# A change to a kernel

A Trainium2 kernel in raw Bass. Each change is traced through the code before it is run; then its result is given, and at the end why.

## The inputs

From the reference program:

~~~python
D_MODEL = 1024
BATCH = 1
SEQ = 512
DEPTH = 1
N_META = 16
BLOCK = 128
PAD = BLOCK - N_META
CHUNK = 64
HG_HEADS = D_MODEL // 128
HG_DK = 128
HG_DV = 128
HG_KDIM = HG_HEADS * HG_DK
HG_WIDTH = HG_HEADS * HG_DV
DA_HEADS = D_MODEL // 128
DA_D = 64
DA_WIDTH = DA_HEADS * 2 * DA_D
ROPE_DIM = DA_D // 4
ROPE_THETA = 500000.0
EPS = 1e-6
PROJ_SIZES = (HG_KDIM, HG_KDIM, HG_WIDTH, HG_WIDTH,
              DA_WIDTH, DA_WIDTH, DA_WIDTH, DA_WIDTH, D_MODEL, D_MODEL)
PROJ_WIDTH = sum(PROJ_SIZES)
kernel_name = "hgrn2_diffattn_gated_hybrid"
_drawn_inputs = setup_inputs
def setup_inputs(seed: int = 0) -> dict:
    key = jax.random.key(seed)
    ks = jax.random.split(key, 14)
    f32 = jnp.float32
    nrm = lambda k, shape, s: jax.random.normal(k, shape, f32) * s
    return {
        "x": nrm(ks[0], (BATCH, SEQ, D_MODEL), 1.0),
        "meta_tokens": nrm(ks[1], (N_META, D_MODEL), 1.0),
        "norm_g": 1.0 + nrm(ks[2], (DEPTH, D_MODEL), 0.02),
        "w_in": nrm(ks[3], (DEPTH, D_MODEL, PROJ_WIDTH), D_MODEL ** -0.5),
        "hg_lb_logits": nrm(ks[4], (DEPTH + 1, HG_KDIM), 0.5),
        "hg_norm_g": 1.0 + nrm(ks[5], (DEPTH, HG_DV), 0.02),
        "da_lambda": nrm(ks[6], (DEPTH, 4, DA_D), 0.1),
        "da_norm_g": 1.0 + nrm(ks[7], (DEPTH, 2 * DA_D), 0.02),
        "w_branch_a": nrm(ks[8], (DEPTH, HG_WIDTH, D_MODEL), HG_WIDTH ** -0.5),
        "w_branch_b": nrm(ks[9], (DEPTH, DA_WIDTH, D_MODEL), DA_WIDTH ** -0.5),
        "w_out": nrm(ks[10], (DEPTH, D_MODEL, D_MODEL), D_MODEL ** -0.5),
        "final_g": 1.0 + nrm(ks[11], (D_MODEL,), 0.02),
    }
def setup_inputs(seed=0):
    import zlib
    import numpy as np
    out = dict(_drawn_inputs(seed))
    spreads = {}
    factors = {'norm_g': 3.44, 'hg_norm_g': 8.0, 'da_norm_g': 8.0, 'final_g': 2.827}
    for name, (base, spread) in spreads.items():
        noise = np.random.default_rng([zlib.crc32(name.encode()), seed]).standard_normal(out[name].shape)
        drawn = base * np.exp(spread * noise) if base else spread * noise
        out[name] = __import__('jax').numpy.asarray(drawn.astype(out[name].dtype))
    for name, factor in factors.items():
        out[name] = (out[name] * factor).astype(out[name].dtype)
    return out
~~~

## The kernel

This version passes the check below. Parts that the changes do not touch are left out, as marked.

~~~python
import numpy as np
import concourse.bass as bass
from concourse import mybir
F32 = mybir.dt.float32
F32R = mybir.dt.float32r
BF16 = mybir.dt.bfloat16
U8 = mybir.dt.uint8
ALU = mybir.AluOpType
ACT = mybir.ActivationFunctionType
AX = mybir.AxisListType
P = 128
D = 1024
SEQ = 512
META = 16
TOK = META + SEQ
KT = D // P
HEADS = D // P
CH = SEQ // P
NT = CH + 1
EPS = 1e-6
LAM_INIT = 0.2
DA_D = 64
SCALE = DA_D ** -0.5
ROPE_DIM = DA_D // 4
ROPE_THETA = 500000.0
NEG = -1e30
HUGE = 3e38
LEVELS = [1 << i for i in range(7)]
X_ORDER = (0, 1, CH, 2, 3)
HQ, HF, HI, HZ, AQ, AK, AV, AZ, GA, GB = (i * D for i in range(10))
UNIT = 1024
SLOTS = 4
RAW = 2
SECTIONS = 8
COLS = (HF, HQ, AK, AQ, HI, HZ, AV, AZ)
AHEAD = 4
T0 = SECTIONS * HEADS
T_UNITS = 4 * KT
O0 = T0 + T_UNITS
ALL_UNITS = O0 + 8
HG_STEPS = ["l1", "l2", "l4", "l8", "l16", "l32", "l64", "keys", "values", "sums", "out", "turn"]
AT_STEPS = ["s0", "s1", "values", "t0", "s2", "a0", "t1", "a1", "t2", "s3", "a2", "t3", "a3", "turn"]
HG, AT = len(HG_STEPS), len(AT_STEPS)
HG_AT = dict(zip(HG_STEPS, (3, 8, 11, 14, 17, 20, 23, 26, 30, 33, 36, 41)))
AT_AT = dict(zip(AT_STEPS, (23, 23, 30, 33, 33, 36, 38, 41, 43, 45, 47, 52, 54, 60)))
# ... lines 46 to 67 left out
def build(nc, x, meta_tokens, norm_g, w_in, lb_logits, hg_norm_g, da_lambda, da_norm_g,
# ... lines 69 to 71 left out
    w_in = w_in.rearrange("l (k p) n -> p (l k) n", p=P)
    w_branch_a = w_branch_a.rearrange("l (k p) n -> p (l k) n", p=P)
    w_branch_b = w_branch_b.rearrange("l (k p) n -> p (l k) n", p=P)
    w_out = w_out.rearrange("l (k p) n -> p (l k) n", p=P)
    def at(name, shape, dt, offset):
        size = int(np.prod(shape[1:])) * {BF16: 2, U8: 1}.get(dt, 4)
        return nc.alloc_sbuf_tensor_at(name, shape, dt, offset=offset), offset + (size + 31) // 32 * 32
# ... lines 79 to 81 left out
    w_raw, o = at("w_raw", [P, RAW, UNIT], F32, o)
    w_hi, o = at("w_hi", [P, SLOTS, UNIT], F32R, o)
    w_lo, o = at("w_lo", [P, SLOTS, UNIT], F32R, o)
# ... lines 85 to 112 left out
    on, o = at("on", [P, CH, P], F32, o)
# ... lines 114 to 142 left out
    def cols(n):
        taken[0] += n
        return small[:, taken[0] - n:taken[0]]
# ... lines 146 to 151 left out
    ps = nc.alloc_psum_tensor("ps", [P, 8, 512], F32)
    def bank(i):
        return ps[:, i, :]
    B_HG, B_S, B_T, B_A = 3, 4, 6, 7
    PAIR = ps[:, 0:2, 0:TOK // 2]
    def level_bank(e):
        return B_S + 1 if e in (2, 4) else B_HG
    sem = nc.alloc_semaphore
    ident_in, norm_in, meta_in, rows_ready, tables_in = (sem(n) for n in (
        "ident_in", "norm_in", "meta_in", "rows_ready", "tables_in"))
    x_loaded = [sem(f"x_loaded{i}") for i in range(CH)]
    xres_loaded, stored = sem("xres_loaded"), sem("stored")
    w_loaded = [sem(f"w_loaded{i}") for i in range(RAW)]
    slot_free = sem("slot_free")
    hi_ready, lo_ready, w_used = sem("hi_ready"), sem("lo_ready"), sem("w_used")
    v_pre, a_pre, g_pre, pe_pre = sem("v_pre"), sem("a_pre"), sem("g_pre"), sem("pe_pre")
    u_ready_hi, u_ready_lo = sem("u_ready_hi"), sem("u_ready_lo")
    x_squared, x_ms, x_rstd, x_normed, x_turned = (sem(n) for n in (
        "x_squared", "x_ms", "x_rstd", "x_normed", "x_turned"))
    sec_taken = sem("sec_taken")
    dve_own = sem("dve_own")
# ... lines 173 to 177 left out
    o_squared, ms_ready, rstd_ready, on_ready, og_ready, oghi_ready, oglo_ready = (sem(n) for n in (
        "o_squared", "ms_ready", "rstd_ready", "on_ready", "og_ready", "oghi_ready", "oglo_ready"))
# ... lines 180 to 184 left out
    o_done, o_taken, o_sq, o_half, o_gained, o_ms, o_rstd, y_left, y_right = (sem(n) for n in (
        "o_done", "o_taken", "o_sq", "o_half", "o_gained", "o_ms", "o_rstd", "y_left", "y_right"))
    def convert_hi(act, u, slot, loads):
        act.wait_ge(w_loaded[slot % RAW], 16 * loads)
        if not isinstance(u, int) or u >= SLOTS:
            act.wait_ge(w_used, u - SLOTS + 1)
        act.activation(w_hi[:, slot, :], w_raw[:, slot % RAW, :], ACT.Copy).then_inc(hi_ready, 1)
    def convert_lo(eng, u, slot):
        eng.wait_ge(hi_ready, u + 1)
        eng.tensor_tensor(w_lo[:, slot, :], w_raw[:, slot % RAW, :], w_hi[:, slot, :].bitcast(F32),
                          ALU.subtract).then_inc(lo_ready, 1)
    def walk(t, at_e, *dims):
        return bass.AP(t.tensor, t.offset + at_e, [list(t.ap[0])] + [list(d) for d in dims])
    HALF = SEQ // 2
    def backwards(a, k):
        return walk(a[:, k, :], META + HALF + P - 1, (P, CH // 2), (-1, P))
    def first_half(t, m):
        return walk(t, 0, (HALF + m, 2), (2 * m, HALF // (2 * m)), (1, m))
    def second_half(t, m):
        return walk(t, m, (HALF - m, 2), (2 * m, HALF // (2 * m)), (1, m))
    def hg(h, step):
        return HG * (h + 1) + HG_STEPS.index(step) + 1
    def atn(h, step):
        return AT * (h + 1) + AT_STEPS.index(step) + 1
    def s_from(b):
        return n_keys(0) if b == 1 else 0
    def n_keys(b):
        return META + (b + 1) * P
    block = nc.Block()
    with block:
        @block.sync
        def _(sp):
            def load(u, slot, src):
                if not isinstance(u, int):
                    sp.wait_ge(lo_ready, u - RAW + 1)
                    sp.sem_inc(slot_free, 1)
                elif u >= RAW:
                    sp.wait_ge(lo_ready, u - RAW + 1)
                slot = slot % RAW
                sp.dma_start(w_raw[:, slot, :].rearrange("p (k n) -> p k n", k=src.shape[1]), src) \
                    .then_inc(w_loaded[slot], 16)
            def section(h, s, u, slot):
                load(u, slot, w_in[:, :, bass.ds(h * P + COLS[s], P)])
            for i in range(CH):
                sp.dma_start(x_in[:, i, :], x[i * P:(i + 1) * P, :]).then_inc(x_loaded[i], 16)
                if i == 1:
                    section(0, 0, 0, 0)
            section(0, 1, 1, 1)
            sp.dma_start(rows_in[0:2 * HEADS, :], lb_logits.rearrange("r (h p) -> (r h) p", p=P)) \
                .then_inc(rows_ready, 16)
            sp.dma_start(rows_in[2 * HEADS:2 * HEADS + 1, :], hg_norm_g).then_inc(rows_ready, 16)
            sp.dma_start(rows_in[2 * HEADS + 1:2 * HEADS + 2, :], da_norm_g).then_inc(rows_ready, 16)
            sp.dma_start(lam_in[:, :, :].rearrange("p r d -> p (r d)"),
                         da_lambda.rearrange("l r d -> l (r d)").to_broadcast([P, 4 * DA_D])) \
                .then_inc(tables_in, 16)
            sp.dma_start(masks[:, :, :, :], c_masks.rearrange("p e r i t -> p e r (i t)")).then_inc(tables_in, 16)
            sp.dma_start(rope[:, :, :], c_rope).then_inc(tables_in, 16)
            sp.dma_start(bias[:, :], c_bias).then_inc(tables_in, 16)
            section(0, 2, 2, 2)
            section(0, 3, 3, 3)
            with sp.Fori(0, HEADS - 1) as h:
                for p in range(SECTIONS):
                    section(h if p < 4 else h + 1, (p + 4) % 8, SECTIONS * h + AHEAD + p, p % 4)
            for p in range(SECTIONS - AHEAD):
                section(HEADS - 1, AHEAD + p, T0 - 4 + p, p)
            for d in range(2):
                for j, col in enumerate((GA, GB)):
                    load(T0 + 2 * d + j, 2 * d + j, w_in[:, :, col + d * P:col + (d + 1) * P])
            for d in range(2):
                for j, w in enumerate((w_branch_a, w_branch_b)):
                    load(T0 + 4 + 2 * d + j, 2 * d + j, w[:, :, d * P:(d + 1) * P])
            with sp.Fori(0, KT // 2 - 1) as i:
                for dd in range(2):
                    u = T0 + 8 + 8 * i + 4 * dd
                    at_d = i * (2 * P) + (2 + dd) * P
                    load(u, 0, w_in[:, :, bass.ds(at_d + GA, P)])
                    load(u + 1, 1, w_in[:, :, bass.ds(at_d + GB, P)])
                    load(u + 2, 2, w_branch_a[:, :, bass.ds(at_d, P)])
                    load(u + 3, 3, w_branch_b[:, :, bass.ds(at_d, P)])
            for c in range(4):
                load(O0 + c, c, w_out[:, 2 * c:2 * c + 2, 0:512])
            sp.wait_ge(w_used, O0 - 2)
            for i in range(CH):
                sp.dma_start(x_res[:, i, :], x[i * P:(i + 1) * P, :]).then_inc(xres_loaded, 16)
            sp.dma_start(g_fin[:, :], final_g.rearrange("(a n) -> a n", a=1).to_broadcast([P, D])) \
                .then_inc(xres_loaded, 16)
            for c in range(4):
                load(O0 + 4 + c, c, w_out[:, 2 * c:2 * c + 2, 512:1024])
            for i in range(CH):
                for half, ready in enumerate((y_left, y_right)):
                    sp.wait_ge(ready, i + 1)
                    sp.dma_start(out[i * P:(i + 1) * P, 512 * half:512 * (half + 1)],
                                 y_out[:, i, 512 * half:512 * (half + 1)]).then_inc(stored, 16)
            sp.wait_ge(stored, 16 * 2 * CH)
        @block.gpsimd
        def _(pool):
            pool.memset(half_neg, -0.5).then_inc(g_pre, 1)
            for tail in (pT[:, CH, :], v_b[:, CH, :], v_a[:, CH, :], k_tok[:, CH - 1, :]):
                pool.memset(tail, 0.0).then_inc(g_pre, 1)
            pool.wait_ge(g_pre, 1)
            for n, i in enumerate(X_ORDER):
                m = P if i < CH else META
                pool.wait_ge(x_ms, n + 1)
                pool.tensor_tensor(rstd[0:m, i:i + 1], ms[0:m, i:i + 1], half_neg[0:m, 0:1], ALU.pow) \
                    .then_inc(x_rstd, 1)
            with pool.Fori(0, 2 * HEADS) as b:
                pool.wait_ge(ms_ready, b + 1)
                pool.tensor_tensor(rstd[:, 0:CH], ms[:, 0:CH], half_neg[:, 0:CH], ALU.pow).then_inc(rstd_ready, 1)
            for t in range(CH):
                pool.wait_ge(o_ms, t + 1)
                pool.tensor_tensor(rstd[:, t:t + 1], ms[:, t:t + 1], half_neg[:, 0:1], ALU.pow).then_inc(o_rstd, 1)
        @block.tensor
        def _(pe):
            def three(dst, w, rhs, start, stop):
                pe.matmul(dst, w[0], rhs[0], start=start, stop=False, skip_group_check=True)
                pe.matmul(dst, w[0], rhs[1], start=False, stop=False, skip_group_check=True)
                return pe.matmul(dst, w[1], rhs[0], start=False, stop=stop, skip_group_check=True)
# ... lines 302 to 316 left out
            def recurrent_out(s, b):
                if s == 1:
                    t = bank(2)[:, b * HALF:(b + 1) * HALF]
                else:
                    t = ps[:, b, b * META:META + HALF]
                return t.rearrange("p (c t) -> p c t", t=P) if b else t
            def recurrent_in(s, b, k):
                if b:
                    return tuple(backwards(a, k) for a in (uT_hi, uT_lo))
                return tuple(a[:, k, META if s == 1 else 0:META + HALF] for a in (uT_hi, uT_lo))
            def groups(n, s, slot, ks):
                if ks[0] == 0:
                    pe.wait_ge(lo_ready, n + 1)
                    if not isinstance(n, int) or n >= 2:
                        pe.wait_ge(sec_taken, n - 1)
# ... lines 332 to 346 left out
            def merge_gate(i, ks):
                n = T0 + i
                if ks[0] == 0:
                    pe.wait_ge(lo_ready, n + 1)
                    pe.wait_ge(sec_taken, n - 1)
                for k in ks:
                    w = tuple(a[:, i, k * P:(k + 1) * P] for a in (w_hi, w_lo))
                    rhs = tuple(a[:, k, META:TOK] for a in (uT_hi, uT_lo))
                    last = three(bank(0 if i % 2 == 0 else 2), w, rhs, k == 0, k == KT - 1)
                if ks[-1] == KT - 1:
                    last.then_inc(w_used, 1)
            def half_section(s, half):
                pe.wait_ge(lo_ready, s + 1)
                pe.wait_ge(u_ready_lo, (3, NT)[half])
                for k in range(KT):
                    last = three(recurrent_out(s, half), tuple(a[:, s, k * P:(k + 1) * P] for a in (w_hi, w_lo)),
                                 recurrent_in(s, half, k), k == 0, k == KT - 1)
                if half == 1:
                    last.then_inc(w_used, 1)
# ... lines 366 to 380 left out
            def level(h, e):
# ... lines 382 to 393 left out
                if e == 7:
                    pe.wait_ge(sec_taken, SECTIONS * h + 5)
                    pe.transpose(dst[0:META, 256:256 + P], vT_a[:, 0:META], ident[:, :])
                m = LEVELS[e - 1]
# ... lines 398 to 403 left out
            def keys_token_major(h):
                pe.wait_ge(lvl_ready, 7 * h + 7)
                pe.wait_ge(lvl_taken, 7 * h + 7)
                for c in range(CH - 1):
                    pe.transpose(bank(B_HG)[:, c * P:(c + 1) * P],
                                 kk[:, META + c * P:META + (c + 1) * P], ident[:, :])
                pe.transpose(bank(B_HG)[0:META, (CH - 1) * P:], kk[:, 0:META], ident[:, :]).then_inc(hg_done, 1)
            def values_token_major(vT, b, done):
                for c in range(CH):
                    mm = pe.transpose(bank(b)[:, c * P:(c + 1) * P],
                                      vT[:, META + c * P:META + (c + 1) * P], ident[:, :])
                mm.then_inc(done, 1)
            def state_sums(h):
                pe.wait_ge(va_ready, h + 1)
                g = bank(B_HG)
                for c in range(CH - 1):
                    pe.matmul(g[:, (c + 1) * P:(c + 2) * P], k_tok[:, c, :], v_a[:, c, :], start=True, stop=True)
                pe.matmul(g[:, 0:P], k_tok[:, CH - 1, :], v_a[:, CH, :], start=True, stop=True) \
                    .then_inc(hg_done, 1)
            def outputs(h):
                pe.wait_ge(st_ready, h + 1)
                for c in range(CH):
                    dst = bank(B_HG)[:, c * P:(c + 1) * P]
                    pe.matmul(dst, aa[:, c, :], v_a[:, c, :], start=True, stop=False)
                    mm = pe.matmul(dst, qq[:, c * P:(c + 1) * P], st[:, c, :], start=False, stop=True)
                mm.then_inc(hg_done, 1)
            def turn(h, branch, b, done):
                pe.wait_ge(on_ready, 2 * h + 1 + branch)
                for c in range(CH):
                    dst = bank(b)[:, c * P:(c + 1) * P]
                    mm = pe.transpose(dst[:, ::-1] if branch == 0 and c >= CH // 2 else dst, on[:, c, :], ident[:, :])
                mm.then_inc(done, 1)
            def scores(h, b):
                if b == 0:
# ... lines 438 to 447 left out
                def meta(comp):
                    return pe.matmul(bank(B_T)[:, comp * META:(comp + 1) * META], qT[half[comp], q_b],
                                     kT[half[comp], 0:META], start=True, stop=True)
# ... lines 451 to 474 left out
            def attend(h, b):
                pe.wait_ge(pT_ready, 4 * h + b + 1)
                dst = bank(B_A)[:, b * P:(b + 1) * P]
                for j in range(b + 1):
                    pe.matmul(dst, pT[:, j, :], v_b[:, j, :], start=(j == 0), stop=False)
                pe.matmul(dst, pT[:, CH, :], v_b[:, CH, :], start=False, stop=True) \
                    .then_inc(at_done, 1)
            def head(h, last):
                for t in range(SECTIONS * KT):
# ... lines 484 to 496 left out
                    if t == AT_AT["values"]:
                        pe.wait_ge(sec_taken, SECTIONS * h + 7)
                        pe.wait_ge(og_ready, 2 * h + 2)
                        values_token_major(vT_b, B_T, at_done)
# ... lines 501 to 520 left out
            head(HEADS - 1, True)
            def product(u, slot, rhs, dst):
                pe.wait_ge(lo_ready, u + 1)
                for k in range(KT):
                    w = tuple(a[:, slot, k * P:(k + 1) * P] for a in (w_hi, w_lo))
                    last = three(dst, w, tuple(a[:, k, :] for a in rhs), k == 0, k == KT - 1)
                last.then_inc(w_used, 1)
            u_x = tuple(a[:, :, META:TOK] for a in (uT_hi, uT_lo))
            branches = (oa_hi, oa_lo), (ob_hi, ob_lo)
            pe.wait_ge(oglo_ready, 2 * HEADS - 1)
            for d in range(2):
                for j in range(2):
                    if (d, j) == (0, 1):
                        pe.wait_ge(oglo_ready, 2 * HEADS)
                        pe.wait_ge(sec_taken, T0 + 4)
                    product(T0 + 4 + 2 * d + j, 2 * d + j, branches[j], bank(4 + 2 * d + j))
# ... lines 537 to 546 left out
            def project(j, c, t):
                for k in range(2):
                    mt = tuple(a[:, 2 * c + k, t * P:(t + 1) * P] for a in (m_hi, m_lo))
                    ws = tuple(a[:, c, 512 * k:512 * (k + 1)] for a in (w_hi, w_lo))
                    last = three(bank(4 * j + t), mt, ws, c == 0 and k == 0, c == 3 and k == 1)
                return last
# ... lines 553 to 568 left out
        def _(act):
# ... lines 570 to 580 left out
            def square_x(n):
                i = X_ORDER[n]
                m = P if i < CH else META
                act.wait_ge(*((x_loaded[i], 16) if i < CH else (meta_in, 16)))
                if n > 0:
                    act.wait_ge(x_squared, n)
                act.activation(x_sq[0:m, :], x_in[0:m, i, :], ACT.Square, accum_out=ss[0:m, i:i + 1]) \
                    .then_inc(x_squared, 1)
            def turned_x(n):
                i = X_ORDER[n]
                act.wait_ge(x_turned, n + 1)
                if i == CH:
                    act.activation(uT_hi[:, :, 0:META], bank(3)[:, 0:KT * META].rearrange("p (k t) -> p k t", k=KT),
                                   ACT.Copy).then_inc(u_ready_hi, 1)
                    return
                for g in range(2):
                    ins = act.activation(uT_hi[:, 4 * g:4 * g + 4, META + i * P:META + (i + 1) * P],
                                         bank(4 + 2 * (i % 2) + g).rearrange("p (k t) -> p k t", k=4), ACT.Copy)
                ins.then_inc(u_ready_hi, 1)
# ... lines 600 to 617 left out
            def take(h, s):
# ... lines 619 to 639 left out
                elif s == 6:
                    act.wait_ge(at_done, atn(h - 1, "t0"))
                    act.activation(pair(vT_b[:, :]), PAIR, ACT.Copy).then_inc(sec_taken, 1)
                else:
                    act.wait_ge(gate_ready, 2 * h + (2 if s == 5 else 3))
                    act.activation(th_z[:, :], bank(2), ACT.Tanh, scale=0.5)
                    gate, gain = (gate_a, gain_a) if s == 5 else (gate_b, gain_b)
                    act.activation(gate[:, :], bank(2), ACT.Copy, scale=gain).then_inc(sec_taken, 1)
            act.wait_ge(g_pre, 5)
            for n in range(AHEAD):
                if n > 0:
                    take(0, n - 1)
                convert_hi(act, n + 3, (n + 3) % SLOTS, (n + 3) // RAW + 1)
            def square(h, branch, b, done, step):
                act.wait_ge(done, step)
                act.activation(sq[:, :, :].rearrange("p c d -> p (c d)"), bank(b), ACT.Square) \
                    .then_inc(o_squared, 1)
            def exps(h, b):
                act.wait_ge(nb_ready, 4 * h + b + 1)
                n = n_keys(b)
                for comp in range(2):
                    e, at_nb = (e1, e2)[comp][:, b % 2, 0:n], 2 * (b % 2) + comp
                    act.activation(e, e, ACT.Exp, bias=nb[:, at_nb:at_nb + 1], scale=-1.0,
                                   accum_out=(l_1, l_2)[comp][:, b:b + 1]).then_inc(exp_done, 1)
            def probs_out(h, b):
                act.wait_ge(at_done, atn(h, f"t{b}"))
                if b == 0:
                    act.activation(v_b[0:META, CH, :], bank(B_T)[0:META, 256:256 + P], ACT.Copy)
                act.activation(pT[:, 0:b + 1, :].rearrange("p j q -> p (j q)"), bank(B_T)[:, 0:(b + 1) * P], ACT.Copy)
                act.activation(pT[0:META, CH, :], bank(B_T if b < CH - 1 else B_A)[0:META, 3 * P:], ACT.Copy) \
                    .then_inc(pT_ready, 1)
            def values_out(h, b, v, done, step, ready):
                act.wait_ge(done, step)
                act.activation(v[:, 0:CH, :].rearrange("p c d -> p (c d)"), bank(b), ACT.Copy).then_inc(ready, 1)
            def rotated_hi(h, n):
                act.wait_ge(rotated, 2 * h + n + 1)
                act.activation((kT_hi, qT_hi)[n][:, :], (kT, qT)[n][:, :], ACT.Copy).then_inc(rothi_ready, 1)
            def split_hi(h, branch):
                act.wait_ge(og_ready, 2 * h + 3 + branch)
                act.activation((oa_hi, ob_hi)[branch][:, bass.ds(h, 1), :].rearrange("p a t -> p (a t)"),
                               og[:, :], ACT.Copy).then_inc(oghi_ready, 1)
            def head(h, last):
                def period(p):
                    if p == 0:
                        take(h, 3)
                    elif p <= SECTIONS - AHEAD:
                        take(h, p + 3)
                    elif not last:
                        take(h + 1, p - 5)
                    else:
                        gate_out(p - 5)
                def conv(p):
                    convert_hi(act, SECTIONS * h + 7 + p, (7 + p) % SLOTS, SECTIONS // RAW * h + (7 + p) // RAW + 1)
                period(0)
# ... lines 694 to 729 left out
            def gate_out(i):
                act.wait_ge(w_used, T0 + i + 1)
                if i == 0:
                    act.wait_ge(on_ready, 2 * HEADS - 1)
                act.activation(tg[:, i, :], bank(0 if i % 2 == 0 else 2), ACT.Tanh, scale=0.5) \
                    .then_inc(sec_taken, 1)
# ... lines 736 to 739 left out
            def merge_hi(d):
                act.wait_ge(m_sum, d + 1)
                act.activation(m_hi[:, bass.ds(d, 1), :].rearrange("p a t -> p (a t)"), t_m[:, 0, :], ACT.Copy,
                               scale=0.5).then_inc(mhi_ready, 1)
            def ahead(u, at_u, loads):
                convert_hi(act, u, at_u % SLOTS, loads)
            for u in range(T0 + 7, T0 + 9):
# ... lines 747 to 751 left out
            with act.Fori(0, KT // 2 - 1) as i:
                for dd in range(2):
                    for j in range(4):
                        at_u = T0 + 11 + 4 * dd + j
                        ahead(8 * i + at_u, at_u, 8 // RAW * i + at_u // RAW + 1)
                        if j in (1, 2):
                            g = j - 1
                            act.wait_ge(w_used, T0 + 8 * i + 8 + 4 * dd + g + 1)
                            act.wait_ge(y_taken, 4 * i + 2 * dd + 2 + g + 1)
                            act.activation(t_gate[:, g, :], bank(4 * dd + g), ACT.Tanh, scale=0.5) \
                                .then_inc(gate_taken, 1)
# ... lines 763 to 765 left out
            def square_out(j, t):
                act.wait_ge(o_taken, CH * j + t + 1)
                if j + t > 0:
                    act.wait_ge(o_sq, CH * j + t)
                act.activation(y_sq[:, :], y_out[:, t, 512 * j:512 * (j + 1)], ACT.Square,
                               accum_out=(ss, ss2)[j][:, t:t + 1]).then_inc(o_sq, 1)
            def finish_left(t):
                act.wait_ge(o_gained, t + 1)
                act.wait_ge(o_rstd, t + 1)
                act.activation(y_out[:, t, 0:512], y_out[:, t, 0:512], ACT.Copy, scale=rstd[:, t:t + 1]) \
                    .then_inc(y_left, 1)
# ... lines 777 to 782 left out
        def _(dve):
            own = [0]
            def pre(ins):
                own[0] += 1
                ins.then_inc(v_pre, 1)
                return own[0]
            def norm_x(n):
                i = X_ORDER[n]
                m = P if i < CH else META
                dve.wait_ge(x_rstd, n + 1)
                if n == 0:
                    dve.wait_ge(norm_in, 16)
                dve.scalar_tensor_tensor(x_in[0:m, i, :], x_in[0:m, i, :], rstd[0:m, i:i + 1], g_in[0:m, :],
                                         ALU.mult, ALU.mult).then_inc(x_normed, 1)
            def mean_x(n):
                i = X_ORDER[n]
                m = P if i < CH else META
                dve.wait_ge(x_squared, n + 1)
                dve.tensor_scalar(ms[0:m, i:i + 1], ss[0:m, i:i + 1], 1.0 / D, EPS, ALU.mult, ALU.add) \
                    .then_inc(x_ms, 1)
            def turned_x(n):
                i = X_ORDER[n]
                dve.wait_ge(u_ready_hi, n + 1)
                if i == CH:
                    dve.tensor_tensor(uT_lo[:, :, 0:META], bank(3)[:, 0:KT * META].rearrange("p (k t) -> p k t", k=KT),
                                      uT_hi[:, :, 0:META].bitcast(F32), ALU.subtract).then_inc(u_ready_lo, 1)
                    return
                for g in range(2):
                    lo, hi = (a[:, 4 * g:4 * g + 4, META + i * P:META + (i + 1) * P] for a in (uT_lo, uT_hi))
                    ins = dve.tensor_tensor(lo, bank(4 + 2 * (i % 2) + g).rearrange("p (k t) -> p k t", k=4),
                                            hi.bitcast(F32), ALU.subtract)
                ins.then_inc(u_ready_lo, 1)
# ... lines 815 to 868 left out
            OWN = 60
            def head(h):
                count = [0]
                def chained():
                    dve.wait_ge(dve_own, OWN * h + count[0])
                def mark(ins):
                    count[0] += 1
                    ins.then_inc(dve_own, 1)
                def chain(ins):
                    mark(ins)
                    chained()
                def conv(p):
                    convert_lo(dve, SECTIONS * h + 7 + p, (7 + p) % SLOTS)
                def gate(branch):
                    dve.wait_ge(sec_taken, SECTIONS * h + 6 + 2 * branch)
                    g = (gate_a, gate_b)[branch][:, :]
                    dve.scalar_tensor_tensor(g, th_z[:, :], 1.0, g, ALU.add, ALU.mult).then_inc(gate_ready, 1)
                first_products = ps[:, B_HG:B_HG + 2, 0:384].rearrange("p b (c t) -> p b c t", c=2)
                def next_level(m):
# ... lines 888 to 925 left out
                def step_level(e):
                    next_level(LEVELS[e - 1])
                    take_level(e)
                def norm(branch, b):
                    if branch == 1:
                        mark(dve.scalar_tensor_tensor(e_l, l_1, EPS, l_1, ALU.mult, ALU.mult))
                    dve.wait_ge(o_squared, 2 * h + branch + 1)
                    chain(dve.tensor_reduce(ss[:, 0:CH], sq[:, :, :], AX.X, ALU.add))
                    if branch == 0:
                        dve.tensor_scalar(ms[:, 0:CH], ss[:, 0:CH], 1.0 / P, EPS, ALU.mult, ALU.add) \
                            .then_inc(ms_ready, 1)
                    else:
                        dve.scalar_tensor_tensor(ms[:, 0:CH], ss[:, 0:CH], 1.0 / P, e_l, ALU.mult, ALU.add) \
                            .then_inc(ms_ready, 1)
                    dve.wait_ge(rstd_ready, 2 * h + branch + 1)
                    r = rstd[:, 0:CH].rearrange("p (c a) -> p c a", a=1).to_broadcast([P, CH, P])
                    dve.tensor_tensor(on[:, :, :], bank(b).rearrange("p (c d) -> p c d", c=CH), r,
                                      ALU.mult).then_inc(on_ready, 1)
                def gated(branch):
                    dve.wait_ge(*((hg_done, hg(h, "turn")) if branch == 0 else (at_done, atn(h, "turn"))))
                    dve.wait_ge(oghi_ready, 2 * h + branch + 2)
                    dve.tensor_tensor(og[:, :], bank((B_HG, B_T)[branch]), (gate_a, gate_b)[branch][:, :], ALU.mult) \
                        .then_inc(og_ready, 1)
                def split_lo(branch):
                    hi, lo = ((oa_hi, oa_lo), (ob_hi, ob_lo))[branch]
                    dve.wait_ge(oghi_ready, 2 * h + branch + 3)
                    at_h = bass.ds(h, 1)
                    dve.tensor_tensor(lo[:, at_h, :].rearrange("p a t -> p (a t)"), og[:, :],
                                      hi[:, at_h, :].rearrange("p a t -> p (a t)").bitcast(F32), ALU.subtract) \
                        .then_inc(oglo_ready, 1)
                def swap_pairs(t):
                    swap = [i + 8 if i < 8 else i - 8 if i < 16 else i for i in range(32)]
                    mark(dve.stream_shuffle(shuf[:, 0:t.shape[1]], t, swap))
                def turn_pairs(t, lo):
                    n = t.shape[1]
                    chained()
                    dve.tensor_tensor(t, t, rope[:, 0, lo:lo + n], ALU.mult)
                    mark(dve.tensor_tensor(shuf[:, 0:n], shuf[:, 0:n], rope[:, 1, lo:lo + n], ALU.mult))
                def add_pairs(t):
                    chained()
                    return dve.tensor_tensor(t, t, shuf[:, 0:t.shape[1]], ALU.add)
                def rotated_lo(n):
                    dve.wait_ge(rothi_ready, 2 * h + n + 1)
                    return dve.tensor_tensor((kT_lo, qT_lo)[n][:, :], (kT, qT)[n][:, :],
                                             (kT_hi, qT_hi)[n][:, :].bitcast(F32), ALU.subtract)
                def masked(b):
                    n = n_keys(b)
                    dve.wait_ge(at_done, atn(h, f"s{max(b, 1)}"))
                    dve.sem_inc(scores_seen, 1)
                    e = [t[:, b % 2, :] for t in (e1, e2)]
                    first = [HUGE, HUGE]
                    at_k, m = (META, n - META) if b == CH - 1 else (0, n)
                    if b == CH - 1:
                        for comp in range(2):
                            first[comp] = nb_meta[:, comp:comp + 1]
                            mark(dve.tensor_tensor_reduce(
                                e[comp][:, 0:META], bank(B_T)[:, comp * META:(comp + 1) * META], bias[:, 0:META],
                                -SCALE, HUGE, ALU.add, ALU.min, first[comp]))
                        chained()
                        dve.sem_inc(scores_seen, 1)
                    for comp in range(2):
                        at_nb = 2 * (b % 2) + comp
                        ins = dve.tensor_tensor_reduce(
                            e[comp][:, at_k:n], bank(B_S + comp)[:, s_from(b):s_from(b) + m], bias[:, SEQ - m:], -SCALE, first[comp],
                            ALU.add, ALU.min, nb[:, at_nb:at_nb + 1])
                    ins.then_inc(nb_ready, 1)
                def probs(b):
                    n = n_keys(b)
                    p1, p2 = e1[:, b % 2, 0:n], e2[:, b % 2, 0:n]
                    dve.wait_ge(exp_done, 8 * h + 2 * b + 2)
                    chain(dve.reciprocal(r_2, l_2[:, b:b + 1]))
                    chain(dve.scalar_tensor_tensor(c_2, l_1[:, b:b + 1], neg_lam, r_2, ALU.mult, ALU.mult))
                    dve.scalar_tensor_tensor(p1, p2, c_2, p1, ALU.mult, ALU.add).then_inc(p_ready, 1)
                hcol = bass.ds(h, 1)
                dve.wait_ge(sec_taken, SECTIONS * h + 2)
                dve.wait_ge(hg_done, hg(h - 1, "out"))
                dve.tensor_scalar(f[:, :], kk[:, :], f_mul[:, hcol], f_add[:, hcol], ALU.mult, ALU.add)
# ... lines 1003 to 1006 left out
                mark(dve.tensor_tensor_scan(to_end[:, META - 2::-1], f[:, META - 1:0:-1], f[:, META - 1:0:-1], 1.0,
                                            ALU.mult, ALU.bypass))
                dve.wait_ge(sec_taken, SECTIONS * h + 3)
                mark(dve.tensor_tensor(qq[:, :].rearrange("p (c t) -> p c t", c=CH), q_1[:, :, 0:P],
                                       f[:, META:].rearrange("p (c t) -> p c t", c=CH), ALU.mult))
                swap_pairs(kT[:, :])
                turn_pairs(kT[:, :], 0)
                dve.tensor_tensor(kk[:, 0:META - 1], kk[:, 0:META - 1], to_end[:, 0:META - 1], ALU.mult)
                dve.wait_ge(sec_taken, SECTIONS * h + 4)
                step_level(1)
                add_pairs(kT[:, :]).then_inc(rotated, 1)
# ... lines 1018 to 1021 left out
                turn_pairs(qT[:, :], META)
                step_level(4)
                add_pairs(qT[:, :]).then_inc(rotated, 1)
                step_level(5)
                rotated_lo(1).then_inc(rope_ready, 1)
                step_level(6)
                conv(0)
                step_level(7)
                masked(0)
                masked(1)
                conv(1)
                probs(0)
                probs(1)
                gate(0)
                dve.wait_ge(hg_done, hg(h, "sums"))
                chain(dve.tensor_copy(st[:, 0, :], bank(B_HG)[:, 0:P]))
                for c in range(CH - 1):
                    ins = dve.scalar_tensor_tensor(st[:, c + 1, :], st[:, c, :], t_of[128][:, c:c + 1],
                                                   bank(B_HG)[:, (c + 1) * P:(c + 2) * P], ALU.mult, ALU.add)
                    if c < CH - 2:
                        chain(ins)
                    else:
                        ins.then_inc(st_ready, 1)
                masked(2)
                conv(2)
                norm(0, B_HG)
                conv(3)
                probs(2)
                gated(0)
                conv(4)
                gate(1)
                masked(3)
                split_lo(0)
                probs(3)
                conv(5)
                conv(6)
                norm(1, B_A)
                conv(7)
                gated(1)
                split_lo(1)
                assert count[0] <= OWN, count
                if count[0] < OWN:
                    dve.sem_inc(dve_own, OWN - count[0])
            with dve.Fori(0, HEADS - 1) as h:
                head(h)
            head(HEADS - 1)
            def merge(d, last_u, gates, banks):
                dve.wait_ge(mlo_ready, d) if not isinstance(d, int) or d > 0 else None
                for b in range(2):
                    dve.wait_ge(w_used, last_u + b)
                    dve.scalar_tensor_tensor(t_m[:, b, :], gates[:, b, :], 1.0, bank(banks + b),
                                             ALU.add, ALU.mult).then_inc(y_taken, 1)
                dve.wait_ge(y_taken, 2 * d + 2)
                dve.tensor_tensor(t_m[:, 0, :], t_m[:, 0, :], t_m[:, 1, :], ALU.add).then_inc(m_sum, 1)
            def merge_lo(d):
                dve.wait_ge(mhi_ready, d + 1)
                at_d = bass.ds(d, 1)
                dve.scalar_tensor_tensor(m_lo[:, at_d, :].rearrange("p a t -> p (a t)"), t_m[:, 0, :], 0.5,
                                         m_hi[:, at_d, :].rearrange("p a t -> p (a t)").bitcast(F32),
                                         ALU.mult, ALU.subtract).then_inc(mlo_ready, 1)
            convert_lo(dve, T0 + 7, (T0 + 7) % SLOTS)
            convert_lo(dve, T0 + 8, (T0 + 8) % SLOTS)
            merge(0, T0 + 5, tg[:, 0:2, :], 4)
            convert_lo(dve, T0 + 9, (T0 + 9) % SLOTS)
            merge_lo(0)
            convert_lo(dve, T0 + 10, (T0 + 10) % SLOTS)
            merge(1, T0 + 7, tg[:, 2:4, :], 6)
            merge_lo(1)
            with dve.Fori(0, KT // 2 - 1) as i:
                for dd in range(2):
                    for j in range(4):
                        at_u = T0 + 11 + 4 * dd + j
                        convert_lo(dve, 8 * i + at_u, at_u % SLOTS)
                    dve.wait_ge(gate_taken, 4 * i + 2 * dd + 6)
                    merge(2 * i + 2 + dd, T0 + 8 * i + 8 + 4 * dd + 3, t_gate, 4 * dd + 2)
                    merge_lo(2 * i + 2 + dd)
            for u in range(O0 + 3, ALL_UNITS):
                convert_lo(dve, u, u % SLOTS)
            dve.wait_ge(xres_loaded, 16 * (CH + 1))
            def add_x(j, t):
                if (j, t) == (0, CH - 1):
                    dve.wait_ge(w_used, O0 + 4)
                else:
                    dve.wait_ge(o_done, t + 1 if j == 0 else CH + t)
                dve.tensor_tensor(y_out[:, t, 512 * j:512 * (j + 1)], bank(4 * j + t),
                                  x_res[:, t, 512 * j:512 * (j + 1)], ALU.add).then_inc(o_taken, 1)
            def gain_left(t):
                dve.wait_ge(o_sq, t + 1)
                dve.tensor_scalar(ss[:, t:t + 1], ss[:, t:t + 1], 1.0 / D, EPS, ALU.mult, ALU.add) \
                    .then_inc(o_half, 1)
                dve.tensor_tensor(y_out[:, t, 0:512], y_out[:, t, 0:512], g_fin[:, 0:512], ALU.mult) \
                    .then_inc(o_gained, 1)
            def mean(t):
                dve.wait_ge(o_half, t + 1)
                dve.wait_ge(o_sq, CH + t + 1)
                dve.scalar_tensor_tensor(ms[:, t:t + 1], ss2[:, t:t + 1], 1.0 / D, ss[:, t:t + 1], ALU.mult,
                                         ALU.add).then_inc(o_ms, 1)
            def finish_right(t):
                dve.wait_ge(o_rstd, t + 1)
                dve.scalar_tensor_tensor(y_out[:, t, 512:], y_out[:, t, 512:], rstd[:, t:t + 1], g_fin[:, 512:],
                                         ALU.mult, ALU.mult).then_inc(y_right, 1)
# ... lines 1123 to 1130 left out
_INS = ["x", "meta_tokens", "norm_g", "w_in", "hg_lb_logits", "hg_norm_g", "da_lambda", "da_norm_g",
        "w_branch_a", "w_branch_b", "w_out", "final_g"]
def kernel(**inputs):
# ... lines 1134 to 1139 left out
    for name, a in laid.items():
        arrays[f"in_{name}"] = a
        args.append(nc.dram_tensor(f"in_{name}", a.shape, mybir.dt.from_np(a.dtype), kind="ExternalInput").ap())
    args.append(nc.dram_tensor("out_0", (1, SEQ, D), F32, kind="ExternalOutput").ap())
# ... lines 1144 to 1147 left out
~~~

## The check

Each version is built for the chip and then run in the instruction-level simulator with its race detector on. The run must end, and the outputs must be finite and agree with the reference within bounds. A version can fail by a data race, a semaphore race, a deadlock, NaN or inf, wrong values, a read of memory that it has not written, or a refusal by the build. The simulator fills memory that was never written with NaN and refuses most reads of bytes that still belong to an earlier tile. The race detector takes semaphore waits and drains, with what follows from them, as order. Queue order serves between TensorE's matmuls and transposes, except in the row-tile case below; on another engine it does not order a compute instruction's write after an earlier compute instruction's read, whatever the distance. It also counts as data races, when nothing orders them, two engines on one PSUM bank and 32-partition quadrant, reads included; two matmuls from different row tiles of one tiling mode into one bank and quadrant; and two Pool instructions in which different Q7 cores both read or both write the same 16 partitions, the cores being counted from each operand's start partition. A wait on an engine's compute instruction covers its earlier compute instructions. Most reads of SBUF or PSUM bytes last written under another tensor's name are refused, padding included.

## Change 1, to the kernel above

~~~diff
--- before.py
+++ after.py
@@ -34,6 +34,7 @@
 SECTIONS = 8
 COLS = (HF, HQ, AK, AQ, HI, HZ, AV, AZ)
 AHEAD = 4
+BY_DMA = 7
 T0 = SECTIONS * HEADS
 T_UNITS = 4 * KT
 O0 = T0 + T_UNITS
@@ -163,6 +164,8 @@
     xres_loaded, stored = sem("xres_loaded"), sem("stored")
     w_loaded = [sem(f"w_loaded{i}") for i in range(RAW)]
     slot_free = sem("slot_free")
+    adds_begun = sem("adds_begun")
+    neg_ready, low_added = sem("neg_ready"), [sem(f"low_added{i}") for i in range(2)]
     hi_ready, lo_ready, w_used = sem("hi_ready"), sem("lo_ready"), sem("w_used")
     v_pre, a_pre, g_pre, pe_pre = sem("v_pre"), sem("a_pre"), sem("g_pre"), sem("pe_pre")
     u_ready_hi, u_ready_lo = sem("u_ready_hi"), sem("u_ready_lo")
@@ -189,10 +192,16 @@
         if not isinstance(u, int) or u >= SLOTS:
             act.wait_ge(w_used, u - SLOTS + 1)
         act.activation(w_hi[:, slot, :], w_raw[:, slot % RAW, :], ACT.Copy).then_inc(hi_ready, 1)
+        if not isinstance(u, int) or u >= BY_DMA:
+            act.activation(w_lo[:, slot, :], w_raw[:, slot % RAW, :], ACT.Copy, scale=-1.0).then_inc(neg_ready, 1)
     def convert_lo(eng, u, slot):
         eng.wait_ge(hi_ready, u + 1)
         eng.tensor_tensor(w_lo[:, slot, :], w_raw[:, slot % RAW, :], w_hi[:, slot, :].bitcast(F32),
                           ALU.subtract).then_inc(lo_ready, 1)
+    def add_raw(pool, p, u, slot):
+        pool.wait_ge(neg_ready, u - BY_DMA + 1)
+        pool.sem_inc(adds_begun, 1)
+        pool.dma_start(w_lo[:, slot, :], w_raw[:, slot % RAW, :], accum_op=ALU.add).then_inc(low_added[p % 2], 16)
     def walk(t, at_e, *dims):
         return bass.AP(t.tensor, t.offset + at_e, [list(t.ap[0])] + [list(d) for d in dims])
     HALF = SEQ // 2
@@ -214,12 +223,16 @@
     with block:
         @block.sync
         def _(sp):
+            def low_seen(h, u):
+                if h is None and u < BY_DMA:
+                    sp.wait_ge(lo_ready, u + 1)
+                    return
+                done = 16 * ((u - BY_DMA) // 2 + 1)
+                sp.wait_ge(low_added[(u - BY_DMA) % 2], done if h is None else 64 * h + done)
+                sp.sem_inc(lo_ready, 1)
             def load(u, slot, src):
-                if not isinstance(u, int):
-                    sp.wait_ge(lo_ready, u - RAW + 1)
-                    sp.sem_inc(slot_free, 1)
-                elif u >= RAW:
-                    sp.wait_ge(lo_ready, u - RAW + 1)
+                if u[0] is not None or u[1] >= RAW:
+                    low_seen(u[0], u[1] - RAW)
                 slot = slot % RAW
                 sp.dma_start(w_raw[:, slot, :].rearrange("p (k n) -> p k n", k=src.shape[1]), src) \
                     .then_inc(w_loaded[slot], 16)
@@ -228,8 +241,8 @@
             for i in range(CH):
                 sp.dma_start(x_in[:, i, :], x[i * P:(i + 1) * P, :]).then_inc(x_loaded[i], 16)
                 if i == 1:
-                    section(0, 0, 0, 0)
-            section(0, 1, 1, 1)
+                    section(0, 0, (None, 0), 0)
+            section(0, 1, (None, 1), 1)
             sp.dma_start(rows_in[0:2 * HEADS, :], lb_logits.rearrange("r (h p) -> (r h) p", p=P)) \
                 .then_inc(rows_ready, 16)
             sp.dma_start(rows_in[2 * HEADS:2 * HEADS + 1, :], hg_norm_g).then_inc(rows_ready, 16)
@@ -240,36 +253,40 @@
             sp.dma_start(masks[:, :, :, :], c_masks.rearrange("p e r i t -> p e r (i t)")).then_inc(tables_in, 16)
             sp.dma_start(rope[:, :, :], c_rope).then_inc(tables_in, 16)
             sp.dma_start(bias[:, :], c_bias).then_inc(tables_in, 16)
-            section(0, 2, 2, 2)
-            section(0, 3, 3, 3)
-            with sp.Fori(0, HEADS - 1) as h:
+            section(0, 2, (None, 2), 2)
+            section(0, 3, (None, 3), 3)
+            for p in range(SECTIONS):
+                section(p // 4, (p + 4) % 8, (None, AHEAD + p), p % 4)
+            with sp.Fori(0, HEADS - 2) as i:
                 for p in range(SECTIONS):
-                    section(h if p < 4 else h + 1, (p + 4) % 8, SECTIONS * h + AHEAD + p, p % 4)
+                    section(i + 1 if p < 4 else i + 2, (p + 4) % 8, (i, SECTIONS + AHEAD + p), p % 4)
             for p in range(SECTIONS - AHEAD):
-                section(HEADS - 1, AHEAD + p, T0 - 4 + p, p)
+                section(HEADS - 1, AHEAD + p, (None, T0 - 4 + p), p)
             for d in range(2):
                 for j, col in enumerate((GA, GB)):
-                    load(T0 + 2 * d + j, 2 * d + j, w_in[:, :, col + d * P:col + (d + 1) * P])
+                    load((None, T0 + 2 * d + j), 2 * d + j, w_in[:, :, col + d * P:col + (d + 1) * P])
             for d in range(2):
                 for j, w in enumerate((w_branch_a, w_branch_b)):
-                    load(T0 + 4 + 2 * d + j, 2 * d + j, w[:, :, d * P:(d + 1) * P])
+                    load((None, T0 + 4 + 2 * d + j), 2 * d + j, w[:, :, d * P:(d + 1) * P])
             with sp.Fori(0, KT // 2 - 1) as i:
                 for dd in range(2):
-                    u = T0 + 8 + 8 * i + 4 * dd
+                    u = T0 + 8 + 4 * dd
                     at_d = i * (2 * P) + (2 + dd) * P
-                    load(u, 0, w_in[:, :, bass.ds(at_d + GA, P)])
-                    load(u + 1, 1, w_in[:, :, bass.ds(at_d + GB, P)])
-                    load(u + 2, 2, w_branch_a[:, :, bass.ds(at_d, P)])
-                    load(u + 3, 3, w_branch_b[:, :, bass.ds(at_d, P)])
+                    load((i, u + 0), 0, w_in[:, :, bass.ds(at_d + GA, P)])
+                    load((i, u + 1), 1, w_in[:, :, bass.ds(at_d + GB, P)])
+                    load((i, u + 2), 2, w_branch_a[:, :, bass.ds(at_d, P)])
+                    load((i, u + 3), 3, w_branch_b[:, :, bass.ds(at_d, P)])
             for c in range(4):
-                load(O0 + c, c, w_out[:, 2 * c:2 * c + 2, 0:512])
+                load((None, O0 + c), c, w_out[:, 2 * c:2 * c + 2, 0:512])
             sp.wait_ge(w_used, O0 - 2)
             for i in range(CH):
                 sp.dma_start(x_res[:, i, :], x[i * P:(i + 1) * P, :]).then_inc(xres_loaded, 16)
             sp.dma_start(g_fin[:, :], final_g.rearrange("(a n) -> a n", a=1).to_broadcast([P, D])) \
                 .then_inc(xres_loaded, 16)
             for c in range(4):
-                load(O0 + 4 + c, c, w_out[:, 2 * c:2 * c + 2, 512:1024])
+                load((None, O0 + 4 + c), c, w_out[:, 2 * c:2 * c + 2, 512:1024])
+            for u in (ALL_UNITS - 2, ALL_UNITS - 1):
+                low_seen(None, u)
             for i in range(CH):
                 for half, ready in enumerate((y_left, y_right)):
                     sp.wait_ge(ready, i + 1)
@@ -287,9 +304,23 @@
                 pool.wait_ge(x_ms, n + 1)
                 pool.tensor_tensor(rstd[0:m, i:i + 1], ms[0:m, i:i + 1], half_neg[0:m, 0:1], ALU.pow) \
                     .then_inc(x_rstd, 1)
-            with pool.Fori(0, 2 * HEADS) as b:
-                pool.wait_ge(ms_ready, b + 1)
+            def rstd_pow(n):
+                pool.wait_ge(ms_ready, n)
                 pool.tensor_tensor(rstd[:, 0:CH], ms[:, 0:CH], half_neg[:, 0:CH], ALU.pow).then_inc(rstd_ready, 1)
+            def low(h, p):
+                add_raw(pool, p, SECTIONS * h + BY_DMA + p, (7 + p) % SLOTS)
+            with pool.Fori(0, HEADS) as h:
+                low(h, 0)
+                low(h, 1)
+                rstd_pow(2 * h + 1)
+                for p in range(2, 7):
+                    low(h, p)
+                rstd_pow(2 * h + 2)
+                low(h, 7)
+            with pool.Fori(0, KT // 2) as i:
+                for p in range(SECTIONS):
+                    low(i + HEADS, p)
+            add_raw(pool, 0, ALL_UNITS - 1, (ALL_UNITS - 1) % SLOTS)
             for t in range(CH):
                 pool.wait_ge(o_ms, t + 1)
                 pool.tensor_tensor(rstd[:, t:t + 1], ms[:, t:t + 1], half_neg[:, 0:1], ALU.pow).then_inc(o_rstd, 1)
@@ -877,8 +908,6 @@
                 def chain(ins):
                     mark(ins)
                     chained()
-                def conv(p):
-                    convert_lo(dve, SECTIONS * h + 7 + p, (7 + p) % SLOTS)
                 def gate(branch):
                     dve.wait_ge(sec_taken, SECTIONS * h + 6 + 2 * branch)
                     g = (gate_a, gate_b)[branch][:, :]
@@ -1025,11 +1054,9 @@
                 step_level(5)
                 rotated_lo(1).then_inc(rope_ready, 1)
                 step_level(6)
-                conv(0)
                 step_level(7)
                 masked(0)
                 masked(1)
-                conv(1)
                 probs(0)
                 probs(1)
                 gate(0)
@@ -1043,20 +1070,14 @@
                     else:
                         ins.then_inc(st_ready, 1)
                 masked(2)
-                conv(2)
                 norm(0, B_HG)
-                conv(3)
                 probs(2)
                 gated(0)
-                conv(4)
                 gate(1)
                 masked(3)
                 split_lo(0)
                 probs(3)
-                conv(5)
-                conv(6)
                 norm(1, B_A)
-                conv(7)
                 gated(1)
                 split_lo(1)
                 assert count[0] <= OWN, count
@@ -1079,24 +1100,15 @@
                 dve.scalar_tensor_tensor(m_lo[:, at_d, :].rearrange("p a t -> p (a t)"), t_m[:, 0, :], 0.5,
                                          m_hi[:, at_d, :].rearrange("p a t -> p (a t)").bitcast(F32),
                                          ALU.mult, ALU.subtract).then_inc(mlo_ready, 1)
-            convert_lo(dve, T0 + 7, (T0 + 7) % SLOTS)
-            convert_lo(dve, T0 + 8, (T0 + 8) % SLOTS)
             merge(0, T0 + 5, tg[:, 0:2, :], 4)
-            convert_lo(dve, T0 + 9, (T0 + 9) % SLOTS)
             merge_lo(0)
-            convert_lo(dve, T0 + 10, (T0 + 10) % SLOTS)
             merge(1, T0 + 7, tg[:, 2:4, :], 6)
             merge_lo(1)
             with dve.Fori(0, KT // 2 - 1) as i:
                 for dd in range(2):
-                    for j in range(4):
-                        at_u = T0 + 11 + 4 * dd + j
-                        convert_lo(dve, 8 * i + at_u, at_u % SLOTS)
                     dve.wait_ge(gate_taken, 4 * i + 2 * dd + 6)
                     merge(2 * i + 2 + dd, T0 + 8 * i + 8 + 4 * dd + 3, t_gate, 4 * dd + 2)
                     merge_lo(2 * i + 2 + dd)
-            for u in range(O0 + 3, ALL_UNITS):
-                convert_lo(dve, u, u % SLOTS)
             dve.wait_ge(xres_loaded, 16 * (CH + 1))
             def add_x(j, t):
                 if (j, t) == (0, CH - 1):
~~~

### Trace

1. Hunks in order.
- `BY_DMA = 7`; semaphores `adds_begun`, `neg_ready`, `low_added[0..1]`.
- `convert_hi` also writes `-w_raw` into `w_lo[:, slot]` for units from 7; `add_raw` issues a Pool accumulate DMA `w_raw` -> `w_lo`.
- SP: `low_seen` replaces the `lo_ready` waits and increments `lo_ready`; unit numbers become pairs `(h, u)`; the first head's loads are unrolled; two `low_seen` calls come after the last loads.
- Pool: adds interleaved with `rstd_pow`, then 32 adds, then one.
- DVE: `conv` and `convert_lo` from unit 7 on are removed.

2. Arithmetic. Does the sum equal the old low part? `w_lo` is F32R, so ACT's scaled copy with -1.0 stores the negated rounded weight, that is, `-w_hi`. The DMA adds the F32 raw weight, giving `w_raw - w_hi`, the old subtraction. Had ACT kept full fp32, the result would be zero, but the output dtype is the same as `w_hi`'s.

3. Operands. The Trainium skill restricts accumulate and cast DMAs to GpSimd, and says an F32R destination always casts; `pool.dma_start` is that issuer. Shapes are [128, 1024] on both sides, so all partitions take part. The skill warns that an accumulate must not overlap another access of its destination. ACT's write precedes it through `neg_ready`; PE reads after `lo_ready`. No overlap there.

4. Counts on Pool. Head 0 adds units 7..14, head 7 units 63..70; the next loop, `low(i + HEADS, p)`, covers 71..102; the single call is unit 103. ACT makes 97 `neg_ready` increments for 7..103, and unit 103 waits for 97. Parity: `p % 2` equals `(u-7) % 2`, since eight units make a trip; 103-7 = 96 is even, matching p = 0.

5. Counts on SP. Unit 9's load calls `low_seen(None, 7)`: `low_added[0] >= 16`. In the loop, i=0, p=0 loads 12 and checks 10: parity 1, value 32, from units 8 and 10. At i=5, p=7 it loads 59 and checks 57: index 17, parity 0, 320+144 = 464; units 7,9,...,57 are 26 adds but 26*16 = 416. That disagrees and is corrected in step 6.

6. For i=5, p=7, `u[1]` is 19, less RAW gives 17; `(17-7)//2+1` is 6, so 96, and 320+96 = 416. It agrees. The tail pair checks 102 and 103. Section heads are preserved: i+1 and i+2 after the unrolled trip.

7. Semaphore mixing. `lo_ready` is raised by DVE for 0..6, then by SP. SP waits for 7 (unit 6, before loading 8) ahead of its first increment, so later values have one source. Can two adds on one `low_added` overlap? Unit 9 is loaded only after SP saw unit 7's 16, so its neg and its add follow. One add per semaphore is in flight.

8. Slot reuse. Unit 11 writes `w_lo` slot 3 after `w_used >= 8`; PE used unit 7 after its add was seen. `w_raw` slot 1 is reloaded with 9 only after unit 7's add, which follows both ACT reads. These accesses are ordered.

9. Removed waits on DVE. `convert_lo(dve, T0 + 7, ...)` waited on ACT, which had written `tg`. Does `merge(0, ...)` still follow `gate_out`? Its wait is `w_used >= T0+5`. PE's `merge_gate(3)` waits `sec_taken >= T0+2`, which covers gates 0 and 1. Gates 2 and 3 are covered by PE's `sec_taken >= T0+4` before unit T0+5. `merge(1)` waits T0+7. Closed.

10. DVE neighbours now adjacent. `probs(0)`, `probs(1)`: c_2 is rewritten after a chained reciprocal, whose wait covers the earlier read. `gated(1)` rewrites `og` after `split_lo(0)`: `at_done` comes from the turn, which follows `on_ready` from the later `norm(1)`. No hole.

11. PE formerly inherited DVE progress from `lo_ready`. Unit 72's bank 0 was read by ACT. Bank 4 (unit T0+12) was read by `merge(0)`: its conversion is in the ACT loop, after lines 747 to 751, left out. Bank 2 at T0+18 follows ACT's `y_taken >= 6`. At the end, `project(0, 0, 2)` writes bank 2, read by merge(6) (`y_taken` 14); unit O0 is converted (dd=1, j=1) before ACT's wait of 13, so of ACT's `y_taken` waits `lo_ready` alone now carries only 12. Whether PE waits for `y_taken` or `mlo_ready` itself is in lines 537 to 546 and 553 to 568, left out. Open risk, not a finding.

12. Head banks. B_T: `values_token_major` follows the explicit `og_ready >= 2h+2`. B_A: `attend` follows `pT_ready`, which follows DVE's probabilities. Products at T0+4: `oglo_ready` covers DVE's reads of banks 4 to 7. These do not use `lo_ready`.

13. Deadlock question. Pool runs `low(h,0)`, `low(h,1)`, then waits `ms_ready >= 2h+1`. Until then unit 8h+9 gets no add and SP cannot load 8h+11. `norm(0)` needs PE's "out" at t=36, inside unit 8h+8 (period 4). That unit is `low(h,1)`, already issued, and SP publishes it before loading 8h+10. PE needs 8h+9 only at t=40. So PE does not close the cycle.

14. ACT could close it: `conv(4)` needs 8h+11 loaded; placed before `square(h, 0)` it would stop ACT, DVE, Pool and SP together. DVE's old order had `conv(2)` before `norm(0)`, so the old code permitted that placement. ACT's order is in lines 694 to 729, left out. `conv(3)` is safe in either place.

15. The second statistic: adds 2..6 precede `rstd_pow(2h+2)`. ACT's `conv(7)` needs `w_used >= 8h+11`, hence t=55, after a3 at t=54, and its load depends on add 5. Add 7 needs neg of 8h+14, which needs no second power. The final SP wait `w_used >= 94` follows `low_seen(97)`, so no cycle there.

16. Weighing. Counters, slot reuse, value and visible orders hold. The riskiest new access is the accumulate into `w_lo`, closed by `sp.wait_ge(low_added[...])` before `sp.sem_inc(lo_ready, 1)`. Two risks rest on unseen lines: a hang through ACT's `conv(4)`, met first in head 0, and PE's bank order at the output projection. The printed lines establish neither, so the forecast is a pass with moderate confidence.

Verdict before the run: it passes the check (chance of passing: 60 in 100).

### Result

The version passed the check. It also gave the right result on a Trainium2 chip.

## Why change 1 passed

A near version failed with a data race:

~~~text
RaceCondition: Single-core race (core 0)
WRITE(w_raw_51) without proper synchronization with prior op READ(w_raw_51) that updates low_added0 to 16, but this WRITE only waited on low_added0 >= 0. Both are SDMA packets (numbered per (queue, engine) ring, over the whole run, in the order their producers registered them): prior is packets on SWDGE queue 0 (qPoolDynamic) engines 0,1,2,3,4,5,6,7,8,9,10,11,12,13,14,15 (#0 on engine 0); current is packets on HWDGE queue of SP (qSPDynamicHW) engines 0,1,2,3,4,5,6,7,8,9,10,11,12,13,14,15 (#20 on engine 0): different DMA queues, and nothing but a waited semaphore orders packets across queues. R [cut]
[cut]
~~~

From that version to this one (the hunks that bear on the fault; 5 others are left out):

~~~diff
--- before.py
+++ after.py
@@ -198,10 +199,8 @@
         eng.tensor_tensor(w_lo[:, slot, :], w_raw[:, slot % RAW, :], w_hi[:, slot, :].bitcast(F32),
                           ALU.subtract).then_inc(lo_ready, 1)
-    def add_raw(pool, p, u, slot, done):
+    def add_raw(pool, p, u, slot):
         pool.wait_ge(neg_ready, u - BY_DMA + 1)
+        pool.sem_inc(adds_begun, 1)
         pool.dma_start(w_lo[:, slot, :], w_raw[:, slot % RAW, :], accum_op=ALU.add).then_inc(low_added[p % 2], 16)
-        if done is not None:
-            pool.wait_ge(low_added[(p - 1) % 2], done)
-            pool.sem_inc(lo_ready, 1)
     def walk(t, at_e, *dims):
         return bass.AP(t.tensor, t.offset + at_e, [list(t.ap[0])] + [list(d) for d in dims])
@@ -225,10 +224,14 @@
         @block.sync
         def _(sp):
+            def low_seen(h, u):
+                if h is None and u < BY_DMA:
+                    sp.wait_ge(lo_ready, u + 1)
+                    return
+                done = 16 * ((u - BY_DMA) // 2 + 1)
+                sp.wait_ge(low_added[(u - BY_DMA) % 2], done if h is None else 64 * h + done)
+                sp.sem_inc(lo_ready, 1)
             def load(u, slot, src):
-                if not isinstance(u, int):
-                    sp.wait_ge(lo_ready, u - RAW + 1)
-                    sp.sem_inc(slot_free, 1)
-                elif u >= RAW:
-                    sp.wait_ge(lo_ready, u - RAW + 1)
+                if u[0] is not None or u[1] >= RAW:
+                    low_seen(u[0], u[1] - RAW)
                 slot = slot % RAW
                 sp.dma_start(w_raw[:, slot, :].rearrange("p (k n) -> p k n", k=src.shape[1]), src) \
@@ -302,7 +309,5 @@
                 pool.tensor_tensor(rstd[:, 0:CH], ms[:, 0:CH], half_neg[:, 0:CH], ALU.pow).then_inc(rstd_ready, 1)
             def low(h, p):
-                add_raw(pool, p, SECTIONS * h + BY_DMA + p, (7 + p) % SLOTS, 64 * h + 16 * ((p + 1) // 2))
-            pool.wait_ge(lo_ready, BY_DMA)
-            pool.sem_inc(low_added[1], 16)
+                add_raw(pool, p, SECTIONS * h + BY_DMA + p, (7 + p) % SLOTS)
             with pool.Fori(0, HEADS) as h:
                 low(h, 0)
~~~

The place most easily broken is the reload of `w_raw` while the Pool DMA still reads it: unit 9 overwrites slot 1, which unit 7's add reads. `low_seen(None, 7)` makes SP run `sp.wait_ge(low_added[0], 16)` before that load, and only then `sp.sem_inc(lo_ready, 1)`. The skill page supplies the rule: the full increment of 16 means that the data landed, and DMAs on different queues have no order without a waited semaphore.

In the near version Pool published completion. Its first call, p = 0 and h = 0, had `done` = 64*0 + 16*((0+1)//2) = 0, so `pool.wait_ge(low_added[1], 0)` held at once. `pool.sem_inc(lo_ready, 1)` then took `lo_ready` from 7 to 8 just after unit 7's add was issued. Unit 9's load waited `lo_ready >= 8` and could overwrite the source. The message fits: a read that raises `low_added0` to 16, a write ordered only by `low_added0 >= 0`. The pair, unit 7's add and unit 9's load, is likely, since the message names no unit. Also, `pool.sem_inc(low_added[1], 16)` raised that semaphore in advance, so the 16 that p = 2 awaits did not include unit 8's add. The near version on a chip: not run.

The trace in hindsight. Step 7 decided it: unit 9 loads only after SP sees unit 7's 16; step 16 names the same line.

Step 5 says "320+144 = 464"; the code gives 320+96 = 416, as step 6 corrects. Step 11 says bank 2 is "read by merge(6) (y_taken 14)"; bank 2 is its b = 0 read, counted 13, and 14 belongs to bank 3. Its count stands for ACT's `y_taken` waits: of these, `lo_ready` for O0 carries only 12. Step 10 gives `probs(0)` and `probs(1)` as neighbours that are now adjacent; they stood next to each other before the change too, since `conv(1)` came before `probs(0)`. Its ordering argument for them holds.

Two doubts rested on left-out lines: ACT's `conv(4)` placement (step 14) and PE's wait before the output projection (step 11). The simulator run shows that neither failed there, and the correct chip result agrees for that run; the lines that close them are not printed. Steps 9 and 13 also lean on the left-out calls in PE's `head`.

To carry over. When a DMA replaces a compute instruction as the last reader of a reloaded buffer, compute the awaited value for the first trips and check that it includes that very DMA's 16. A wait for 0, or a semaphore raised in advance when the awaited value does not count the advance, publishes the buffer too early.
